# A change to a kernel

A Trainium2 kernel in Tile. Each change is traced through the code before it is run; then its result is given, and at the end why.

## The inputs

From the reference program:

~~~python
D_MODEL = 1024
BATCH = 1
SEQ = 2048
DEPTH = 1
DEC_BATCH = 1
DEC_SEQ = 32
PAST_LEN = 1024
CHUNK = 64
BAND_CHUNKS = 8
WINDOW_A = BAND_CHUNKS * CHUNK
H_A = 8
HD_A = 64
MAX_REL = 128
H_B = 4
DK_B = 64
DV_B = 128
GK_RANK = 16
GK_NORM = 16.0
GLA_BLOCK = 16
D_FF = 2816
CONV_W = 3
EPS = 1e-6
NEG_INF = -1e30
W_A = H_A * HD_A
W_BK = H_B * DK_B
W_BV = H_B * DV_B
IN_SIZES = (W_A, W_A, W_A, W_BK, W_BK, W_BV, W_BV, GK_RANK, D_MODEL, D_MODEL)
D_IN = 3 * W_A + 2 * W_BK + 2 * W_BV + GK_RANK + 2 * D_MODEL
kernel_name = 'hybrid_chunkband_gla_convffn_step'
_drawn_inputs = setup_inputs
def setup_inputs(seed: int = 0) -> dict:
    key = jax.random.key(seed)
    ks = jax.random.split(key, 26)
    kv_rows = min(WINDOW_A, PAST_LEN)
    def nrm(k, shape, scale):
        return jax.random.normal(k, shape, jnp.float32) * scale
    return {
        'x_prompt': nrm(ks[0], (BATCH, SEQ, D_MODEL), 1.0),
        'x_sample': nrm(ks[1], (DEC_BATCH, DEC_SEQ, D_MODEL), 1.0),
        'cache_k_a': nrm(ks[2], (DEPTH, DEC_BATCH, kv_rows, H_A, HD_A), 1.0),
        'cache_v_a': nrm(ks[3], (DEPTH, DEC_BATCH, kv_rows, H_A, HD_A), 1.0),
        'state_gla': nrm(ks[4], (DEPTH, DEC_BATCH, H_B, DK_B, DV_B), 1.0),
        'state_conv': nrm(ks[5], (DEPTH, DEC_BATCH, CONV_W - 1, 2 * D_FF), 1.0),
        'c_prompt': nrm(ks[6], (BATCH, D_MODEL), 1.0),
        'c_sample': nrm(ks[7], (DEC_BATCH, D_MODEL), 1.0),
        'w_ada': nrm(ks[8], (DEPTH, D_MODEL, 6 * D_MODEL), 0.5 * D_MODEL ** -0.5),
        'b_ada': nrm(ks[9], (DEPTH, 6 * D_MODEL), 0.01),
        'g_pre_mix': 1.0 + nrm(ks[10], (DEPTH, D_MODEL), 0.05),
        'g_post_mix': 1.0 + nrm(ks[11], (DEPTH, D_MODEL), 0.05),
        'g_pre_ffn': 1.0 + nrm(ks[12], (DEPTH, D_MODEL), 0.05),
        'g_post_ffn': 1.0 + nrm(ks[13], (DEPTH, D_MODEL), 0.05),
        'w_in': nrm(ks[14], (DEPTH, D_MODEL, D_IN), D_MODEL ** -0.5),
        'w_gk2': nrm(ks[15], (DEPTH, GK_RANK, W_BK), GK_RANK ** -0.5),
        'b_gk': nrm(ks[16], (DEPTH, W_BK), 0.1),
        'rel_bias': nrm(ks[17], (DEPTH, H_A, 2 * MAX_REL + 1), 0.5),
        'g_gla': 1.0 + nrm(ks[18], (DEPTH, DV_B), 0.05),
        'w_br_a': nrm(ks[19], (DEPTH, W_A, D_MODEL), W_A ** -0.5),
        'w_br_b': nrm(ks[20], (DEPTH, W_BV, D_MODEL), W_BV ** -0.5),
        'w_out': nrm(ks[21], (DEPTH, D_MODEL, D_MODEL), D_MODEL ** -0.5),
        'w_up': nrm(ks[22], (DEPTH, D_MODEL, 2 * D_FF), D_MODEL ** -0.5),
        'w_dw': nrm(ks[23], (DEPTH, CONV_W, 2 * D_FF), CONV_W ** -0.5),
        'b_dw': nrm(ks[24], (DEPTH, 2 * D_FF), 0.01),
        'w_down': nrm(ks[25], (DEPTH, D_FF, D_MODEL), D_FF ** -0.5),
    }
def setup_inputs(seed=0):
    import zlib
    import numpy as np
    out = dict(_drawn_inputs(seed))
    spreads = {}
    factors = {'g_post_mix': 4.072, 'g_post_ffn': 3.934, 'rel_bias': 3.326, 'g_gla': 3.955, 'b_dw': 8.0}
    for name, (base, spread) in spreads.items():
        noise = np.random.default_rng([zlib.crc32(name.encode()), seed]).standard_normal(out[name].shape)
        drawn = base * np.exp(spread * noise) if base else spread * noise
        out[name] = __import__('jax').numpy.asarray(drawn.astype(out[name].dtype))
    for name, factor in factors.items():
        out[name] = (out[name] * factor).astype(out[name].dtype)
    return out
~~~

## The kernel

This version passes the check below. Parts that the changes do not touch are left out, as marked.

~~~python
from contextlib import ExitStack
import numpy as np
import concourse.bass as bass
import concourse.tile as tile
from concourse import mybir
from concourse.masks import make_identity
from concourse._compat import with_exitstack
F32 = mybir.dt.float32
F32R = mybir.dt.float32r
U8 = mybir.dt.uint8
AF = mybir.ActivationFunctionType
OP = mybir.AluOpType
AX = mybir.AxisListType
PSUM = bass.MemoryType.PSUM
DRAM = bass.MemoryType.DRAM
D = 1024
KD = 8
TP, TS = 2048, 32
T = TP + TS
NT = 17
HA, HD = 8, 64
FF = 2816
MF = 22
EPS = 1e-6
NEG = -1e30
NCOL = 1552
NB = 416
ND = 260
WIN = 5136
def rows_of(t):
    return 128 if t < 16 else TS
def dap(ap, offset, dims):
    return bass.AP(tensor=ap.tensor, offset=ap.offset + offset, ap=dims)
def f32(ap):
    return ap.bitcast(F32)
def parts(c0, n):
    out = []
    if c0 < TP:
        out.append((0, min(n, TP - c0), 0))
    if c0 + n > TP:
        out.append((max(0, TP - c0), n, 1))
    return out
@with_exitstack
def encoder_step(ctx: ExitStack, tc: tile.TileContext, I, O):
    nc = tc.nc
    def pool(st, name, bufs=1, **kw):
        return st.enter_context(tc.tile_pool(name=name, bufs=bufs, reuse_waits="tile", **kw))
    def split(hi, lo, src, keep=False):
        i = nc.scalar.activation(hi, src, AF.Copy)
        if keep:
            tc.keep_in_program_order(i)
        nc.vector.tensor_sub(lo, src, f32(hi))
    def mm3(out, terms, first=True, last=True):
        n = len(terms)
        for i, (ah, al, bh, bl) in enumerate(terms):
            nc.tensor.matmul(out, ah, bh, start=first and i == 0, stop=False)
            nc.tensor.matmul(out, ah, bl, start=False, stop=False)
            nc.tensor.matmul(out, al, bh, start=False, stop=last and i == n - 1)
    ctx.enter_context(tc.manual_schedule(engines={mybir.EngineType.PE}))
    consts = pool(ctx, "consts")
    dram = ctx.enter_context(tc.tile_pool(name="dram", bufs=1, space=DRAM))
    ident = consts.tile([128, 128], F32, name="ident")
    make_identity(nc, ident)
    eps = consts.tile([128, 1], F32, name="eps")
    nc.vector.memset(eps, EPS)
    onef = consts.tile([128, 128], F32, name="onef")
    nc.vector.memset(onef, 1.0)
    ones = consts.tile([128, 128], F32R, name="ones")
    nc.vector.tensor_copy(ones, onef)
    mod = consts.tile([128, 6, KD, 2], F32, name="mod")
    bada = consts.tile([128, 6, KD], F32, name="bada")
    gch = consts.tile([128, 4, KD], F32, name="gch")
    sc = consts.tile([128, KD, 2], F32, name="sc")
    ct = consts.tile([128, KD, 2], F32, name="ct")
    nc.sync.dma_start(ct, I["cT"])
    nc.sync.dma_start(bada, I["b_ada"])
    nc.sync.dma_start(gch, I["g_ch"])
    nc.scalar.activation(sc, ct, AF.Sigmoid)
    nc.vector.tensor_mul(sc, sc, ct)
    def ln_exp_table():
        tc.keep_in_program_order(nc.scalar.preload_act_table_set("natural_log_exp_and_others"))
    qs = dram.tile([HA, 128, T], F32, name="qs")
    ks = dram.tile([HA, 128, T], F32, name="ks")
    qbT = dram.tile([256, T], F32, name="qbT")
    kbT = dram.tile([256, T], F32, name="kbT")
    sgT = dram.tile([2048, T], F32, name="sgT")
    vn = dram.tile([T, NCOL], F32, name="vn")
    nbD = dram.tile([HA, 128, 256], F32, name="nbD")
    modD = dram.tile([2, 4 * D], F32, name="modD")
    yaT = dram.tile([512, T], F32, name="yaT")
    ybT = dram.tile([512, T], F32, name="ybT")
# ... lines 92 to 97 stand in the diff
        nc.vector.tensor_add(m, src, bada[:, v, ks_].unsqueeze(2).to_broadcast([128, n, 2]))
        g = {1: 0, 2: 1, 4: 2, 5: 3}.get(v)
        if g is not None:
            gg = gch[:, g, ks_].unsqueeze(2).to_broadcast([128, n, 2])
            nc.vector.scalar_tensor_tensor(m, m, 1.0 if v in (1, 4) else 0.0, gg, op0=OP.add, op1=OP.mult)
    def rstd_bcast(pl, pps, tag, s, n, w, bufs=1):
        sh = pl.tile([128, w], F32R, name="sh", tag="sh")
        sl = pl.tile([128, w], F32R, name="sl", tag="sl")
        split(sh[:, :n], sl[:, :n], s)
        def finish():
            p = pps.tile([128, 512], F32, name="pst", tag=tag)
            nc.tensor.matmul(p[:, :n], ones, sh[:, :n], start=True, stop=False)
            nc.tensor.matmul(p[:, :n], ones, sl[:, :n], start=False, stop=True)
            r0 = pl.tile([128, w], F32, name="rst0", tag="sh")
            t = pl.tile([128, w], F32, name="rstt", tag="sl")
            r = pl.tile([128, w], F32, name="rstd", tag="rstd", bufs=bufs)
            nc.scalar.activation(r0[:, :n], p[:, :n], AF.Ln, bias=eps, scale=1.0 / D)
            nc.scalar.activation(r0[:, :n], r0[:, :n], AF.Exp, scale=-0.5)
            nc.vector.scalar_tensor_tensor(t[:, :n], p[:, :n], D * EPS, r0[:, :n], op0=OP.add, op1=OP.mult)
            nc.vector.scalar_tensor_tensor(t[:, :n], t[:, :n], -0.5 / D, r0[:, :n], op0=OP.mult, op1=OP.mult)
            nc.vector.scalar_tensor_tensor(r[:, :n], t[:, :n], 1.5, r0[:, :n], op0=OP.add, op1=OP.mult)
            return r[:, :n]
        return finish
    w_in = I["w_in"]
    TA = 4 * NB
    arena = pool(ctx, "arena")
    hA = [arena.tile([128, KD, TA], F32R, name=f"hA{x}") for x in range(2)]
    hB = []
    def h_at(x, k, c0, n):
        return hA[x][:, k, c0:c0 + n] if c0 < TA else hB[x][:, k, c0 - TA:c0 - TA + n]
    ar2 = ctx.enter_context(ExitStack())
    mix = ctx.enter_context(ExitStack())
    psm = pool(mix, "psm", bufs=2, space=PSUM)
    def w_pieces(wp, c0, n, w, kp, wr=2):
        hi = wp.tile([128, KD, w], F32R, name="wh", tag="wh")
        lo = wp.tile([128, KD, w], F32R, name="wl", tag="wl")
        def piece(kk):
            raw = wp.tile([128, kp, w], F32, name="wr", tag="wr", bufs=wr)
            nc.sync.dma_start(raw[:, :, :n], dap(w_in, kk * 128 * WIN + c0, [[WIN, 128], [128 * WIN, kp], [1, n]]))
            nc.scalar.activation(hi[:, kk:kk + kp, :n], raw[:, :, :n], AF.Copy)
            nc.vector.tensor_sub(lo[:, kk:kk + kp, :n], raw[:, :, :n], f32(hi[:, kk:kk + kp, :n]))
        return (hi, lo), [lambda kk=kk: piece(kk) for kk in range(0, KD, kp)]
    def load_w(wp, c0, n, w, kp, wr=2):
        hl_, steps = w_pieces(wp, c0, n, w, kp, wr)
        for f in steps:
            f()
        return hl_
    def t_evac(stg, kind, c, b, p):
        cols = slice(NB * b, NB * b + NB)
        if kind in "qk":
            qh = stg.tile([128, NB], F32R, name="qh", tag="qh")
            ql = stg.tile([128, NB], F32R, name="ql", tag="ql")
            if kind == "q":
                nc.scalar.activation(qh, p, AF.Copy, scale=0.125)
                nc.vector.scalar_tensor_tensor(ql, p, 0.125, f32(qh), op0=OP.mult, op1=OP.subtract)
            else:
                split(qh, ql, p)
            dst = qs if kind == "q" else ks
            for x, r0, q_ in ((qh, 0, nc.scalar), (ql, 64, nc.sync)):
# ... lines 157 to 166 left out
        if kind == "g":
            nc.scalar.activation(x, p, AF.Tanh, scale=0.5)
            dst = sgT
        elif kind == "Q":
            nc.scalar.activation(x, p, AF.Copy, scale=0.125)
            dst = qbT
        else:
            nc.vector.tensor_copy(x, p)
            dst = kbT
# ... lines 176 to 178 left out
    NH = 208
    late_w = {}
    with ExitStack() as st:
# ... lines 182 to 195 left out
        XK = {}
        POOL = {2: (1, 3, 5, 7)}
        def prep_load(hb, q_=nc.sync):
# ... lines 199 to 203 left out
        def prep_stats(hb, add):
            sq = pp.tile([128, 2, NH], F32, name="sq", tag="sq", bufs=2)
# ... lines 206 to 259 left out
        first = [("Q", 1536), ("K", 1792)]
        w0, steps = zip(*[w_pieces(wp, c0, 256, 272, 2, 2) for _, c0 in first])
# ... lines 262 to 266 left out
            return [psx.tile([128, 512], F32, name="px", tag="px") for _ in range(4)]
# ... lines 268 to 276 left out
        r0 = fin0()
# ... lines 278 to 329 left out
        f3 = fins.pop(3)()
# ... lines 331 to 392 left out
            acc = wa.tile([128, 2, 512], F32, name="acc", tag="acc")
# ... lines 394 to 443 left out
        def side():
            yield from bias_tables()
            for blk in range(4, 12):
                yield from mod_late(blk)
            yield
            yield from mod_turn()
        side_ = side()
        n_chunks = [(512, 2048), (768, 2304), (1024, 2560), (1280, 2816), (0, 1024), (256, 1280)]
        for x, (c0, w0_) in enumerate(n_chunks):
# ... lines 453 to 468 left out
        for x, (kind, c, c0) in enumerate(chunks):
# ... lines 470 to 483 left out
        for _ in range(n):
# ... lines 485 to 545 left out
            ah = gp.tile([128, 256], F32R, name="ah", tag="ah")
            al = gp.tile([128, 256], F32R, name="al", tag="al")
# ... lines 548 to 609 left out
            po = pO.tile([128, 4, 128], F32, name="po", tag="po")
# ... lines 611 to 660 left out
        def step(gen):
            if gen is not None:
                next(gen, None)
# ... lines 664 to 698 left out
    SEG = 348
    W = SEG + 2
    def area(a, at, k, n):
        return a[:, at:at + k * n].rearrange("p (k n) -> p k n", k=k)
    def gates_of(dp, b, m):
        sg = dp.tile([128, 2, ND], F32, name="sgd", tag="sgd", bufs=4)
        for x, (src, r0) in enumerate(((sgT, 128 * m), (mbT, 128 * m))):
# ... lines 706 to 716 left out
        return hi, lo, [gates_of(dp, b, m) for m in range(3)]
    with ExitStack() as st:
# ... lines 719 to 724 left out
        psY = pool(att_st, "psY", space=PSUM)
# ... lines 726 to 760 left out
                def values():
                    nc.scalar.activation(vs[:, :, 0, :], vr, AF.Copy)
                    nc.gpsimd.tensor_sub(vs[:, :, 1, :], vr, f32(vs[:, :, 0, :]))
# ... lines 764 to 857 left out
            py = psY.tile([128, 256], F32, name="py", tag="py")
# ... lines 859 to 876 left out
                    def values(kt_):
                        return Vg[kt_ // 4][1][:, kt_ % 4].rearrange("p a d -> p (a d)")
# ... lines 879 to 892 left out
            ya = at_.tile([64, 256], F32, name="ya", tag="ya", bufs=2)
# ... lines 894 to 901 left out
        fA, fB = [[x.rearrange("p k t -> p (k t)") for x in h] for h in (hA, hB)]
# ... lines 903 to 925 left out
        def raw_y(src, n, b):
            out = []
            for k, tag in ((0, "wh"), (2, "wl")):
                raw = wt.tile([128, KD, 128], F32R, name="ybr", tag=tag)
                raw = f32(raw.rearrange("p a b -> p (a b)")[:, :2 * n]).rearrange("p (k n) -> p k n", k=2)
# ... lines 931 to 943 left out
        def branch_b():
            was = iter([(k, half) for half in range(2) for k in range(4)])
            for b in range(5):
                cols = slice(NB * b, NB * b + NB)
                for m in range(KD):
                    ms = slice(128 * m, 128 * m + 128)
                    if b == 0 and m in (0, 2, 4):
                        load_wb(m // 2 + 1)
                    if b < 4 and m == 2:
                        raws = raw_y(ybT, NB, b + 1)
                    if b < 4 and m == 4:
                        split_y(yb_[b + 1], raws)
                    if b == 4 and m == 1:
                        raws = raw_y(yaT, ND, 0)
# ... lines 958 to 964 left out
                    wh, wl = [x[:, :, 128 * (m % 2):128 * (m % 2) + 128] for x in wb_[m // 2]]
                    for k in range(4):
                        mm3(p[:, :NB], [(wh[:, k], wl[:, k], yb_[b][0][:, k], yb_[b][1][:, k])],
                            first=k == 0, last=k == 3)
# ... lines 969 to 982 left out
        def ustep(u):
            if u is not None:
                next(u)
# ... lines 986 to 994 left out
        whole = (3 * left + sum(own)) / len(units)
        due = 0.0
        for x, (h, g) in enumerate(units):
# ... lines 998 to 1006 left out
            events.sort(key=lambda e: e[0])
            for _, gen in events:
                if gen is not None:
                    next(gen, None)
            for _ in cur:
                pass
        att_st.close()
        pX = pool(ctx, "mhl", side="right")
        mhl = pX.tile([128, 12 * W], F32R, name="mhl", tag="mhl")
        mh, ml = area(mhl, 0, KD, ND), area(mhl, KD * ND, KD, ND)
        fp0 = pool(ctx, "ff0", side="right")
        s1 = ctx.enter_context(ExitStack())
        dp = pool(s1, "dD1", side="right")
        loads = block_loads(dp, 0, ya_)
        pull(filler, 1 << 20)
    mix.close()
    psX = pool(ctx, "psX", bufs=2, space=PSUM)
    psY = pool(ctx, "psY", bufs=3, space=PSUM)
    psR = pool(ctx, "psR", space=PSUM)
    s3 = ctx.enter_context(ExitStack())
    d3 = pool(s3, "dD3")
    ln_exp_table()
    def last_weights():
        raws = []
        for k in range(4, KD):
            if k % 2 == 0:
                raw = d3.tile([128, KD, ND], F32, name="wq", tag="oD", bufs=2).rearrange("p k n -> p (k n)")
            raws.append(raw[:, D * (k % 2):D * (k % 2) + D])
            nc.sync.dma_start(raws[-1], I["w_out"][128 * k:128 * k + 128, :])
        for k in range(4, KD):
            for c in range(0, D, 256):
                split(wo_[0][k][:, c:c + 256], wo_[1][k][:, c:c + 256], raws[k - 4][:, c:c + 256])
                yield
    def merge(b, loads, step, each=lambda m: None):
        hi, lo, sgs = loads
        for m in range(KD):
            ms = slice(128 * m, 128 * m + 128)
            each(m)
# ... lines 1045 to 1051 stand in the diff
            nc.scalar.activation(mh[:, m], sg[:, 0], AF.Copy, scale=0.5)
            nc.vector.scalar_tensor_tensor(ml[:, m], sg[:, 0], 0.5, f32(mh[:, m]), op0=OP.mult, op1=OP.subtract)
            if m < KD - 2 and m % 2 == 0:
                step()
    def project(b, step):
        t0 = ND * b
        o = d3.tile([128, KD, ND], F32, name="oD", tag="oD", bufs=2)
        sa = d3.tile([128, ND], F32, name="sa", tag="sa")
        def mms(p, m, ks_):
            ms = slice(128 * m, 128 * m + 128)
            mm3(p[:, :ND], [(wo_[0][k][:, ms], wo_[1][k][:, ms], mh[:, k], ml[:, k]) for k in ks_],
                first=ks_[0] == 0, last=ks_[-1] == KD - 1)
        head = [psY.tile([128, 512], F32, name="po", tag="po") for _ in range(3)]
        for k in range(KD - 1):
            next(rest, None)
            for m, p in enumerate(head):
                mms(p, m, [k])
        for m in range(KD):
            if m < 3:
                p = head[m]
                mms(p, m, [KD - 1])
            else:
                p = psY.tile([128, 512], F32, name="po", tag="po")
                mms(p, m, range(KD))
            nc.scalar.copy(o[:, m], p[:, :ND])
            if m == 0:
                nc.scalar.activation(sa, p[:, :ND], AF.Square)
            else:
                sq = d3.tile([128, ND], F32, name="sqD", tag="sqD", bufs=2)
                nc.scalar.activation(sq, p[:, :ND], AF.Square)
                nc.vector.tensor_add(sa, sa, sq)
            step()
            if m >= 2:
                step()
        return norms(t0, o, rstd_bcast(d3, psR, "pr", sa, ND, ND))
    def norms(t0, o, fin):
        def load(m):
            xt = d3.tile([128, ND], F32, name="xD", tag="xD", bufs=3)
            nc.sync.dma_start(xt, I["xT"][128 * m:128 * m + 128, t0:t0 + ND])
            return xt
        xs = [load(m) for m in range(2)]
        yield
        yield
        r = fin()
        sa = d3.tile([128, ND], F32, name="sa2", tag="sa2")
        for m in range(KD):
            if m + 2 < KD:
                xs.append(load(m + 2))
            for a, e, s in parts(t0, ND):
                nc.vector.scalar_tensor_tensor(o[:, m, a:e], o[:, m, a:e], mod[:, 2, m, s:s + 1], r[:, a:e],
                                               op0=OP.mult, op1=OP.mult)
            nc.gpsimd.tensor_add(o[:, m], o[:, m], xs[m])
            if m == 0:
                nc.scalar.activation(sa, o[:, m], AF.Square)
            else:
                sq = d3.tile([128, ND], F32, name="sqD", tag="sqD", bufs=2)
                nc.scalar.activation(sq, o[:, m], AF.Square)
                nc.vector.tensor_add(sa, sa, sq)
            nc.sync.dma_start(x1T[128 * m:128 * m + 128, t0:t0 + ND], o[:, m])
            if m < KD - 1:
                yield
        fin = rstd_bcast(d3, psR, "pr", sa, ND, ND)
        yield
        yield
        yield
        yield
        r = fin()
        for m in range(KD):
            h2 = d3.tile([128, ND], F32, name="h2", tag="h2", bufs=2)
            mul = nc.gpsimd if m % 2 else nc.vector
            mul.tensor_mul(h2, o[:, m], r)
            for a, e, s in parts(t0, ND):
# ... lines 1124 to 1136 stand in the diff
            for _ in range(2):
                next(rest, None)
    for b in range(NBLK - 1):
        merge(b, loads, step, each)
        loads = block_loads(dp, b + 1)
# ... lines 1142 to 1374 stand in the diff
    t = np.arange(128)[None, :]
    inter = s <= t
    end = s > t
    def level(w):
        mid = t // (2 * w) * (2 * w) + w
        return np.where(t >= mid, (s >= mid) & (s <= t), (s > t) & (s < mid))
    mid = t // 32 * 32 + 15
    diag = np.where(t > mid, (s > mid) & (s <= t), 0.0) - np.where(t < mid, (s > t) & (s <= mid), 0.0)
    cmat = np.concatenate([x.astype(np.float32) for x in (inter, end, level(64), level(32), diag)], axis=1)
    cmask = ((s // 32 == t // 32) & (s <= t)).astype(np.float32)
    return cmat, cmask
_OUTS = {"yT": (1024, 2080), "k_aT": (512, 544), "v_a": (544, 512), "gla_prompt": (256, 128),
         "gla_sample": (256, 128), "conv": (128, 44, 4)}
def kernel(**inputs):
    import concourse.bacc as bacc
    from concourse.bass_utils import run_bass_kernel_spmd
    a = {k: np.asarray(v) for k, v in inputs.items()}
    h = {k: a[k][0] for k in ("w_ada", "w_in", "w_br_a", "w_br_b", "w_out", "w_up", "w_down", "g_gla")}
    h["xT"] = np.concatenate([a["x_prompt"][0], a["x_sample"][0]], 0).T
# ... lines 1394 to 1407 left out
    arrays, I, O = {}, {}, {}
    for k, v in h.items():
        v = np.ascontiguousarray(v)
        arrays[f"in_{k}_dram"] = v
        I[k] = nc.dram_tensor(f"in_{k}_dram", v.shape, mybir.dt.from_np(v.dtype), kind="ExternalInput").ap()
    for k, shape in _OUTS.items():
        O[k] = nc.dram_tensor(f"out_{k}_dram", shape, F32, kind="ExternalOutput").ap()
    with tile.TileContext(nc) as tc:
        encoder_step(tc, I, O)
    r = run_bass_kernel_spmd(nc, [arrays], core_ids=[0]).results[0]
    r = {k: r[f"out_{k}_dram"] for k in _OUTS}
    y = np.ascontiguousarray(r["yT"].T)
    k = np.ascontiguousarray(r["k_aT"].T).reshape(544, 8, 64)
    v = r["v_a"].reshape(544, 8, 64)
    conv = np.ascontiguousarray(r["conv"].transpose(2, 1, 0)).reshape(4, 5632)
    gla = [r[x].reshape(1, 1, 4, 64, 128) for x in ("gla_prompt", "gla_sample")]
    return (y[None, :2048], y[None, 2048:], k[None, None, :512], v[None, None, :512], gla[0], conv[None, None, :2],
            k[None, None, 512:], v[None, None, 512:], gla[1], conv[None, None, 2:])
~~~

## The check

Each version is built for the chip and then run in the instruction-level simulator with its race detector on. The run must end, and the outputs must be finite and agree with the reference within bounds. A version can fail by a data race, a semaphore race, a deadlock, NaN or inf, wrong values, a read of memory that it has not written, or a refusal by the build. The simulator fills memory that was never written with NaN and refuses most reads of bytes that still belong to an earlier tile. Tile gives a tile its slot at its first write; tiles of one tag take their slots in the order in which the code first writes them, while other ready work may be reordered; a deadlock over slots is found when the kernel is built.

## Change 1, to the kernel above

~~~diff
--- before.py
+++ after.py
@@ -92,6 +92,8 @@
     mbT = dram.tile([D, T], F32, name="mbT")
     x1T = dram.tile([D, T], F32, name="x1T")
     h2T = dram.tile([D, T], F32, name="h2T")
+    hT = dram.tile([3, 4, 512, 350], F32, name="hT")
+    actD = dram.tile([3, MF, 128, 2, 348], F32, name="actD")
     def mod_finish(v, k0, n, src):
         ks_ = slice(k0, k0 + n)
         m = mod[:, v, ks_, :]
@@ -1045,7 +1047,9 @@
             if m + 3 < KD:
                 sgs.append(gates_of(dp, b, m + 3))
             sg = sgs[m]
-            p = psX.tile([128, 512], F32, name="px", tag=f"x{m % 2}")
+            if m % 2 == 0:
+                ad = psX.tile([128, 2, 512], F32, name="ad", tag="ad")
+            p = ad[:, m % 2]
             mm3(p[:, :ND], [(wa_[0][k][:, ms], wa_[1][k][:, ms], hi[:, k], lo[:, k]) for k in range(4)])
             nc.vector.scalar_tensor_tensor(sg[:, 0], sg[:, 0], 1.0, p[:, :ND], op0=OP.add, op1=OP.mult)
             nc.gpsimd.tensor_add(sg[:, 0], sg[:, 0], sg[:, 1])
@@ -1124,13 +1128,56 @@
                 nc.scalar.activation(h2[:, a:e], h2[:, a:e], AF.Identity, bias=mod[:, 3, m, s:s + 1],
                                      scale=mod[:, 4, m, s:s + 1])
             nc.sync.dma_start(h2T[128 * m:128 * m + 128, t0:t0 + ND], h2)
+            if m == KD - 1:
+                ndone[0] += 1
             if m % 2:
                 yield
     NBLK = T // ND
     queue = []
+    ndone = [0]
+    lens = (SEG, SEG, SEG - 2, SEG - 2, SEG - 2, SEG - 2)
+    segs = [(sum(lens[:i]), n) for i, n in enumerate(lens)]
+    WP = (W, W - 2, W)
+    def load_h(raw, pieces, w):
+        for x, k, i in pieces:
+            t0 = segs[i][0]
+            rows = h2T[128 * k:128 * k + 128, :]
+            r = raw[:, x]
+            if i == 0:
+                nc.gpsimd.memset(r[:, 0:2], 0.0)
+                nc.sync.dma_start(r[:, 2:w], rows[:, 0:w - 2])
+            elif i < 5:
+                nc.sync.dma_start(r[:, 0:w], rows[:, t0 - 2:t0 - 2 + w])
+            else:
+                o = TP - t0 + 2
+                nc.sync.dma_start(r[:, 0:o], rows[:, t0 - 2:TP])
+                nc.gpsimd.memset(r[:, o:o + 2], 0.0)
+                nc.sync.dma_start(r[:, o + 2:o + 2 + TS], rows[:, TP:T])
+    def h_tile():
+        return fp0.tile([128, 2, W], F32, name="ht", tag="ht", bufs=3)
+    def sums(p):
+        w = WP[p]
+        for j in range(4):
+            x, y = h_tile(), h_tile()
+            load_h(x, [(0, j, 2 * p), (1, j, 2 * p + 1)], w)
+            load_h(y, [(0, 4 + j, 2 * p), (1, 4 + j, 2 * p + 1)], w)
+            yield
+            x0, x1, y0, y1 = x[:, 0, :w], x[:, 1, :w], y[:, 0, :w], y[:, 1, :w]
+            nc.gpsimd.tensor_sub(x0, x1, x0)
+            nc.gpsimd.tensor_sub(x1, y1, x1)
+            nc.gpsimd.tensor_sub(y1, y1, x0)
+            nc.gpsimd.tensor_sub(y0, y0, y1)
+            for i, v in ((0, x), (2, y)):
+                nc.sync.dma_start(dap(hT, ((4 * p + i) * 512 + 128 * j) * W, [[W, 128], [512 * W, 2], [1, w]]), v[:, :, :w])
+            yield
+    sumq = [(3, sums(0)), (6, sums(1)), (8, sums(2))]
+    def sum_step():
+        while sumq and ndone[0] >= sumq[0][0] and next(sumq[0][1], 1) == 1:
+            sumq.pop(0)
     def step():
         while queue and next(queue[0], 1) == 1:
             queue.pop(0)
+        sum_step()
     rest = last_weights()
     def each(m):
         if m >= 2:
@@ -1142,233 +1189,358 @@
         queue.append(project(b, step))
     merge(NBLK - 1, loads, step)
     s1.close()
-    lens = (SEG, SEG, SEG - 2, SEG - 2, SEG - 2, SEG - 2)
-    segs = [(sum(lens[:i]), n) for i, n in enumerate(lens)]
-    fp = pool(ctx, "ff", side="right")
+    ffst = ctx.enter_context(ExitStack())
+    fp = pool(ffst, "ff", side="right")
     cw = fp0.tile([128, 44, 4], F32, name="cw")
     stT = fp0.tile([128, 44, 2], F32, name="stT")
     uc = fp0.tile([128, 44, 4], F32, name="uc")
     nc.sync.dma_start(cw, I["conv_w"])
     nc.sync.dma_start(stT, I["conv_st"])
-    H2 = [[area(fA[1], KD * W * (2 * i + x), KD, W) for x in range(2)] for i in range(2)]
-    WU = [[[area(fA[0], c + 1024 * (2 * x + y), KD, 128) for y in range(2)] for x in range(2)] for c in (9216, 4096)]
-    WD = [[a[:, c + D * y:c + D * y + D] for y in range(2)]
-          for a, c in ((fA[0], 0), (fA[0], 2048), (fA[1], 4 * KD * W))]
-    ACT = [mhl[:, 2 * W * i:2 * W * i + 2 * W].rearrange("p (y w) -> p y w", y=2) for i in range(6)]
-    def load_seg(i):
-        t0, n = segs[i]
-        last = t0 + n == T
-        hi, lo = H2[i % 2]
-        w = 2 + n + (2 if last else 0)
+    OPS = ("B11", "T2", "T1", "B21", "T3", "B22", "T4")
+    HP = [[area(a, c + 4 * W * x, 4, W) for x in range(2)]
+          for a, c in [(fA[1], 8 * W * i) for i in range(4)] + [(fA[0], 8 * W * i) for i in range(4)]
+          + [(fB[0], 0), (fB[1], 0)]]
+    HB = {"B11": (0, 0), "B21": (4, 0), "B22": (4, 1)}
+    HT = {"T1": 0, "T3": 1, "T4": 2, "T2": 3}
+    HO = {}
+    def load_ops(todo):
+        raws = {}
+        def load(i):
+            p, x, j = todo[i]
+            w = WP[p]
+            raws[i] = raw = h_tile()
+            if x in HB:
+                k, s = HB[x]
+                load_h(raw, [(y, k + j + y, 2 * p + s) for y in range(2)], w)
+            else:
+                nc.sync.dma_start(raw[:, :, :w], dap(hT, ((4 * p + HT[x]) * 512 + 128 * j) * W,
+                                                     [[W, 128], [128 * W, 2], [1, w]]))
+        todo = [(p, x, j) for p, x in todo for j in (0, 2)]
+        load(0)
+        if len(todo) > 1:
+            load(1)
+        yield
+        for i, (p, x, j) in enumerate(todo):
+            if i + 2 < len(todo):
+                load(i + 2)
+            hi, lo = HO[p, x] = HP[(7 * p + OPS.index(x)) % 10]
+            w = WP[p]
+            split(hi[:, j:j + 2, :w], lo[:, j:j + 2, :w], raws.pop(i)[:, :, :w])
+            yield
+    RING = [(fA[0], 9216 + 1024 * i) for i in range(4)] + [(fB[1], 2048)] + [(fB[1], 1024 * i) for i in range(2)] \
+        + [(fB[0], 1024 * i) for i in range(3)] + [(fA[1], 11200 + 1024 * i) for i in range(2)]
+    LIVE = {}
+    def ring(key):
+        for a, c in RING:
+            if not any(x is a and abs(y - c) < 1024 for x, y in LIVE.values()):
+                LIVE[key] = a, c
+                RING.remove((a, c))
+                RING.append((a, c))
+                return [area(a, c + 512 * x, 4, 128) for x in range(2)]
+    f2 = None
+    ups = iter([(p, m) for p in range(3) for m in range(MF)])
+    RU, WO, srcs = [], {}, [fp]
+    def load_up():
+        for p, m in ups:
+            raws = []
+            src = srcs[-1]
+            srcs.insert(0, srcs.pop())
+            for x in range(2):
+                raw = src.tile([128, KD, 128], F32, name="wur", tag=f"wur{x}")
+                nc.sync.dma_start(raw, dap(I["w_up"], x * FF + 128 * m, [[2 * FF, 128], [128 * 2 * FF, KD], [1, 128]]))
+                raws.append(raw)
+            RU.append((p, m, raws))
+            break
+    def weights():
+        while RU:
+            p, m, (a, g) = RU.pop(0)
+            a11, a12, a21, a22 = a[:, 0:4], a[:, 4:8], g[:, 0:4], g[:, 4:8]
+            s = [fp.tile([128, 4, 128], F32, name=f"s{i}", tag=f"s{i}") for i in range(4)]
+            for x, y in (("A11", a11), ("S2", s[1]), ("S1", s[0]), ("A12", a12), ("S3", s[2]), ("S4", s[3]), ("A22", a22)):
+                if x == "A11":
+                    nc.gpsimd.tensor_add(s[0], a21, a22)
+                    nc.gpsimd.tensor_sub(s[1], s[0], a11)
+                elif x == "S1":
+                    nc.gpsimd.tensor_sub(s[2], a11, a21)
+                    nc.gpsimd.tensor_sub(s[3], a12, s[1])
+                hi, lo = WO[p, m, x] = ring((p, m, x))
+                nc.scalar.activation(hi, y, AF.Copy)
+                sub = nc.gpsimd if x == "A22" else nc.vector
+                sub.tensor_sub(lo, y, f32(hi))
+                if x == "A22":
+                    load_up()
+                yield
+    U3 = fp.tile([128, W], F32, name="u3")
+    def prod(out, p, m, x, y, first):
+        wh, wl = WO[p, m, x]
+        hi, lo = HO[p, y]
+        w = WP[p]
+        for k in range(4):
+            for i, (l_, r_) in enumerate(((wh, hi), (wh, lo), (wl, hi))):
+                nc.tensor.matmul(out[:, :w], l_[:, k], r_[:, k, :w], start=first and k == 0 and i == 0,
+                                 stop=k == 3 and i == 2, skip_group_check=True)
+        del LIVE[p, m, x]
+    def conv_outputs(u, c):
+        o = TP - segs[5][0] + 2
+        nc.vector.tensor_copy(u[:, o:o + 2], stT[:, c, :])
+        nc.vector.tensor_copy(uc[:, c, 0:2], u[:, o - 2:o])
+        nc.vector.tensor_copy(uc[:, c, 2:4], u[:, o + TS:o + TS + 2])
+    def conv(y, u, c, o):
+        nc.scalar.activation(y[:, :, :o], u[:, :, 2:2 + o], AF.Identity, bias=cw[:, c, 3:4], scale=cw[:, c, 2:3])
+        for j in (1, 0):
+            nc.vector.scalar_tensor_tensor(y[:, :, :o], u[:, :, j:j + o], cw[:, c, j:j + 1], y[:, :, :o],
+                                           op0=OP.mult, op1=OP.add)
+    def g_half(p, m, b, p1, ya):
+        w = WP[p]
+        o = w - 2
+        prod(b, p, m, "A22", "T4", False)
+        nc.vector.tensor_add(CG[:, 0, :w], b[:, :w], p1[:, 0, :w])
+        conv(YG, CG, m + MF, o)
+        nc.vector.tensor_mul(ya[:, :, :o], ya[:, :, :o], YG[:, :, :o])
+        nc.sync.dma_start(actD[p, m, :, :, :o], ya[:, :, :o])
+    def up(p, m, prev, side):
+        w = WP[p]
+        o = w - 2
+        ad = psX.tile([128, 2, 512], F32, name="ad", tag="ad")
+        p1, ya = P1[m % 2], YA[m % 2]
+        prod(ad[:, 0], p, m, "A11", "B11", True)
+        nc.scalar.copy(p1[:, 0, :w], ad[:, 0, :w])
+        side()
+        if prev:
+            g_half(*prev)
+        side()
+        b = psY.tile([128, 512], F32, name="po", tag="po")
+        prod(b, p, m, "S2", "T2", True)
+        nc.vector.tensor_add(U2[:, 0, :w], b[:, :w], p1[:, 0, :w])
+        side()
+        prod(ad[:, 1], p, m, "S1", "T1", True)
+        nc.scalar.copy(P5[:, 0, :w], ad[:, 1, :w])
+        side()
+        prod(ad[:, 0], p, m, "A12", "B21", False)
+        side()
+        prod(b, p, m, "S3", "T3", False)
+        nc.vector.tensor_add(U3[:, :w], b[:, :w], p1[:, 0, :w])
+        nc.gpsimd.tensor_add(CG[:, 1, :w], U3[:, :w], P5[:, 0, :w])
+        if p == 2:
+            conv_outputs(CG[:, 1], m + MF)
+        side()
+        prod(ad[:, 1], p, m, "S4", "B22", False)
+        nc.vector.tensor_add(ad[:, 1, :w], ad[:, 1, :w], U2[:, 0, :w])
+        if p == 2:
+            conv_outputs(ad[:, 1], m)
+        conv(ya, ad, m, o)
+        nc.scalar.activation(ya[:, :, :o], ya[:, :, :o], AF.Gelu_apprx_tanh)
+        side()
+        return p, m, b, p1, ya
+    AP_ = [(fA[1], i) for i in range(3, 8)] + [(fA[0], i) for i in range(9)] + [(fB[0], 0), (fB[0], 1)] \
+        + [(fB[1], 0), (fB[1], 1)] + [(fA[1], i) for i in (0, 1, 2, 8)]
+    AO, WD = {}, {}
+    def load_acts(p):
+        o = WP[p] - 2
+        raws = {}
         def load(k):
-            raw = fp0.tile([128, W], F32, name="h2r", tag="h2r", bufs=4)
-            rows = h2T[128 * k:128 * k + 128, :]
-            if t0 == 0:
-                nc.gpsimd.memset(raw[:, 0:2], 0.0)
-                nc.sync.dma_start(raw[:, 2:2 + n], rows[:, 0:n])
-            elif not last:
-                nc.sync.dma_start(raw[:, 0:2 + n], rows[:, t0 - 2:t0 + n])
-            else:
-                o = TP - t0 + 2
-                nc.sync.dma_start(raw[:, 0:o], rows[:, t0 - 2:TP])
-                nc.gpsimd.memset(raw[:, o:o + 2], 0.0)
-                nc.sync.dma_start(raw[:, o + 2:o + 2 + TS], rows[:, TP:T])
-            return raw
-        def steps():
-            raws = [load(k) for k in range(3)]
+            if k < MF:
+                raws[k] = h_tile()
+                nc.sync.dma_start(raws[k][:, :, :o], actD[p, k, :, :, :o])
+        load(0)
+        load(1)
+        yield
+        for k in range(MF):
+            load(k + 2)
+            a, i = AP_[k]
+            hi, lo = AO[p, k] = [a[:, 4 * SEG * i + 2 * SEG * x:4 * SEG * i + 2 * SEG * (x + 1)]
+                                 .rearrange("p (s w) -> p s w", s=2) for x in range(2)]
+            split(hi[:, :, :o], lo[:, :, :o], raws.pop(k)[:, :, :o])
             yield
-            for k in range(KD):
-                if k + 3 < KD:
-                    raws.append(load(k + 3))
-                nc.scalar.activation(hi[:, k, :w], raws[k][:, :w], AF.Copy)
-                sub = nc.gpsimd if i < 2 and k % 2 else nc.vector
-                sub.tensor_sub(lo[:, k, :w], raws[k][:, :w], f32(hi[:, k, :w]))
+    def down_weights():
+        RING[:] = [(fr, 1024 * i) for i in range(5)]
+        todo = [(p, m, q) for p in range(3) for m in range(KD) for q in range(3)]
+        raws = []
+        def load():
+            if todo:
+                p, m, q = todo.pop(0)
+                n = min(8, MF - 8 * q)
+                raw = f2.tile([128, KD, 128], F32, name="wdr", tag=f"wur{nraw[0] % 2}")
+                nraw[0] += 1
+                nc.sync.dma_start(raw[:, :n], dap(I["w_down"], 1024 * q * D + 128 * m, [[D, 128], [128 * D, n], [1, 128]]))
+                raws.append((p, m, q, n, raw))
+        nraw = [0]
+        load()
+        load()
+        while raws:
+            p, m, q, n, raw = raws.pop(0)
+            for j in range(0, n, 4):
+                e = min(4, n - j)
+                key = p, m, 2 * q + j // 4
+                place = ring(key)
+                while not place:
+                    yield
+                    place = ring(key)
+                hi, lo = WD[key] = place
+                split(hi[:, :e], lo[:, :e], raw[:, j:j + e])
+                if j + 4 >= n:
+                    load()
                 yield
-        return (hi, lo, t0, w, last), steps()
-    ups = iter([m for _ in range(3) for m in range(MF)])
-    downs = iter([m for _ in range(3) for m in range(MF)])
-    RU, RD, DW, nwd = [], [], {}, [0]
-    def load_up():
-        for m in ups:
-            for x in range(2):
-                raw = fp.tile([128, KD, 128], F32, name="wur", tag="wur", bufs=2)
-                nc.sync.dma_start(raw, dap(I["w_up"], x * FF + 128 * m, [[2 * FF, 128], [128 * 2 * FF, KD], [1, 128]]))
-                RU.append((raw, WU[m % 2][x]))
-            break
-    def split_up(keep=False):
-        if RU:
-            raw, w = RU.pop(0)
-            split(w[0], w[1], raw, keep)
-    def load_down():
-        for m in downs:
-            raw = fp.tile([128, D], F32, name="wdr", tag="wdr", bufs=2)
-            nc.sync.dma_start(raw, I["w_down"][128 * m:128 * m + 128, :])
-            RD.append((m, raw))
-            break
-    def split_down():
-        m, raw = RD.pop(0)
-        DW[m] = w = WD[nwd[0] % 4]
-        nwd[0] += 1
-        split(w[0], w[1], raw)
-    def conv_outputs(p, c, o):
-        nc.vector.tensor_copy(p[:, o:o + 2], stT[:, c, :])
-        nc.vector.tensor_copy(uc[:, c, 0:2], p[:, o - 2:o])
-        nc.vector.tensor_copy(uc[:, c, 2:4], p[:, o + TS:o + TS + 2])
-    pending = []
-    AS, nact = {}, [0]
-    f2 = None
-    def up(m, si, H, side=lambda: None):
-        hi, lo, t0, n, last = H[si]
-        ys = []
-        o = n - 2
-        for x in range(2):
-            c = m + MF * x
-            wh, wl = WU[m % 2][x]
-            p = psX.tile([128, 512], F32, name="px", tag=f"x{x}")
-            mm3(p[:, :n], [(wh[:, k], wl[:, k], hi[:, k, :n], lo[:, k, :n]) for k in range(KD)])
-            if last:
-                conv_outputs(p, c, TP - t0 + 2)
-            y = fp.tile([128, W], F32, name=f"y{x}", tag=f"y{x}", bufs=2)
-            nc.scalar.activation(y[:, :o], p[:, 2:n], AF.Identity, bias=cw[:, c, 3:4], scale=cw[:, c, 2:3])
-            nc.vector.scalar_tensor_tensor(y[:, :o], p[:, 1:n - 1], cw[:, c, 1:2], y[:, :o],
-                                           op0=OP.mult, op1=OP.add)
-            nc.vector.scalar_tensor_tensor(y[:, :o], p[:, 0:n - 2], cw[:, c, 0:1], y[:, :o],
-                                           op0=OP.mult, op1=OP.add)
-            ys.append(y)
-            side()
-        nc.scalar.activation(ys[0][:, :o], ys[0][:, :o], AF.Gelu_apprx_tanh)
-        nc.vector.tensor_mul(ys[0][:, :o], ys[0][:, :o], ys[1][:, :o])
-        a = AS[m, si] = ACT[nact[0] % 8]
-        nact[0] += 1
-        split(a[:, 0, :o], a[:, 1, :o], ys[0][:, :o])
-        side()
-    def down(g, si, H, side=lambda: None):
-        ms = (2 * g, 2 * g + 1)
-        final = g == MF // 2 - 1
-        hi, lo, t0, n, last = H[si]
-        o = n - 2
-        ac = ACC[si]
-        for m in range(KD):
-            cs = slice(128 * m, 128 * m + 128)
-            p = psY.tile([128, 512], F32, name="po", tag="po")
-            mm3(p[:, :o], [(DW[k][0][:, cs], DW[k][1][:, cs], AS[k, si][:, 0, :o], AS[k, si][:, 1, :o])
-                           for k in ms])
-            if g == 0:
-                nc.scalar.copy(ac[:, m, :o], p[:, :o])
-            else:
-                nc.vector.tensor_add(ac[:, m, :o], ac[:, m, :o], p[:, :o])
-            if final:
-                if m == 0:
-                    sa = f2.tile([128, W], F32, name="saF", tag="saF")
-                    nc.scalar.activation(sa[:, :o], ac[:, m, :o], AF.Square)
-                else:
-                    sq = f2.tile([128, W], F32, name="sqF", tag="sqF", bufs=3)
-                    nc.scalar.activation(sq[:, :o], ac[:, m, :o], AF.Square)
-                    nc.vector.tensor_add(sa[:, :o], sa[:, :o], sq[:, :o])
-                for a, e, t, s in token_cols(t0, o, last):
-                    nc.scalar.activation(ac[:, m, a:e], ac[:, m, a:e], AF.Copy, scale=mod[:, 5, m, s:s + 1])
-            side()
-        if final:
-            pending.append(post(rstd_bcast(f2, psR, "pr", sa[:, :o], o, W), ac, o, t0, last))
-    def token_cols(t0, o, last):
-        if last:
-            e = TP - t0
-            return [(0, e, t0, 0), (e + 2, o, TP, 1)]
-        return [(0, o, t0, 0)]
-    def post(fin, ac, o, t0, last):
-        cols = token_cols(t0, o, last)
-        def rows(dst, m):
-            return [dap(dst, 128 * m * T + t, [[T, 128], [128 * T, 2], [1, e - a]]) for a, e, t, s in cols]
-        def x1_load(m):
-            x1 = f2.tile([128, 2, W], F32, name="x1", tag="x1", bufs=4)
-            for (a, e, t, s), src in zip(cols, rows(x1T, m)):
-                nc.sync.dma_start(x1[:, :, a:e], src)
-            return x1
-        xs = [x1_load(m) for m in range(0, KD, 2)]
-        for _ in range(4):
-            yield
-        ln_exp_table()
-        r = fin()
-        for _ in range(2):
-            yield
-        for m in range(KD):
-            x = xs[m // 2]
-            i = nc.vector.tensor_mul(ac[:, m, :o], ac[:, m, :o], r)
-            tc.keep_in_program_order(i)
-            for a, e, t, s in cols:
-                add = nc.vector if last and m % 2 else nc.gpsimd
-                add.tensor_add(ac[:, m, a:e], ac[:, m, a:e], x[:, m % 2, a:e])
-            if m % 2:
-                for (a, e, t, s), dst in zip(cols, rows(O["yT"], m - 1)):
-                    nc.sync.dma_start(dst, ac[:, m - 1:m + 1, a:e])
-            if m < KD - 1:
-                yield
-    def stepper(q, n=1):
-        def run():
-            for _ in range(n):
-                while q and next(q[0], 1) == 1:
-                    q.pop(0)
-        return run
-    hq = []
-    hstep = stepper(hq)
-    H = []
-    for i in range(2):
-        h, steps = load_seg(i)
-        H.append(h)
-        hq.append(steps)
-    hstep()
+    def all_weights():
+        yield from weights()
+        yield from down_weights()
+    wq = all_weights()
     load_up()
-    hq.insert(1, (split_up(True) for _ in range(2)))
+    hq = [load_ops([(0, x) for x in OPS[:4]])]
+    def hstep():
+        while hq and next(hq[0], 1) == 1:
+            hq.pop(0)
+    early = [5]
     def first():
         step()
         hstep()
+        if early[0]:
+            early[0] -= 1
+            next(wq)
     queue.append(project(NBLK - 1, first))
-    load_up()
-    load_down()
-    for sb in range(3):
-        def side():
-            if sb == 0:
+    for _ in range(2):
+        next(wq)
+    hq.append(load_ops([(0, x) for x in OPS[4:]]))
+    while hq:
+        hstep()
+    work = pX.tile([128, 12 * W], F32, name="work", tag="mhl")
+    def mhl_area(i, n):
+        return work[:, W * i:W * i + W * n].rearrange("p (x w) -> p x w", w=W)
+    def mhl_flat(c):
+        return work[:, c:c + 2 * SEG].rearrange("p (x w) -> p x w", w=SEG)
+    YA = [mhl_area(0, 2), mhl_area(2, 2)]
+    CG, YG = mhl_area(4, 2), mhl_area(6, 2)
+    P1 = [mhl_area(8, 1), mhl_area(9, 1)]
+    P5, U2 = mhl_area(10, 1), mhl_area(11, 1)
+    prev = None
+    for p in range(3):
+        for m in range(MF):
+            def side():
                 step()
-            hstep()
-            stepper(pending)()
-        for m in range(MF):
-            split_up()
-            split_up()
-            load_up()
-            split_down()
-            load_down()
-            if m < MF - 1:
-                for si in range(2):
-                    while m == 0 and len(hq) > 1 - si:
-                        hstep()
-                    up(m, si, H, side)
-                if sb == 0 and m == 2:
-                    while queue:
-                        step()
-                    s3.close()
-                    ar2.close()
-                    f2 = pool(ctx, "ff2")
-                    ACC = [f2.tile([128, KD, W], F32, name=f"acc{i}") for i in range(2)]
-                    more = f2.tile([128, 4 * W], F32R, name="act2")
-                    WD.append([fA[0][:, 8192:8192 + D], f2.tile([128, D], F32R, name="wd3")])
-                    ACT += [area(more, 2 * W * i, 2, W) for i in range(2)]
-                ready = 1 if sb == 0 and m < 4 else 0
-                if m >= 2 and m % 2 == ready and m < MF - 2:
-                    for si in range(2):
-                        down(m // 2 - 1, si, H)
-        nH = []
-        for si in range(2):
-            up(MF - 1, si, H, side)
-            if sb < 2:
-                h, steps = load_seg(2 * sb + 2 + si)
-                nH.append(h)
-                hq.append(steps)
-            down(MF // 2 - 2 + si, 0, H, side)
-        for g in (2, 1):
-            down(MF // 2 - g, 1, H, side)
-        H = nH
+                next(wq, None)
+                hstep()
+            if p < 2:
+                if m in (14, 16, 18):
+                    hq.append(load_ops([(p + 1, OPS[(m - 14) // 2])]))
+                elif m == MF - 1:
+                    hq.append(load_ops([(p + 1, x) for x in OPS[3:]]))
+            prev = up(p, m, prev, side)
+            if p == 0 and f2 is None and not queue:
+                s3.close()
+                f2 = pool(ctx, "ff2")
+                fr = f2.tile([128, 5 * 1024], F32R, name="ring")
+                RING[:] = [(fr, 1024 * i) for i in range(5)] + [(fA[0], 11200 + 1024 * i) for i in range(2)] \
+                    + [(fA[1], 11200 + 1024 * i) for i in range(2)]
+                srcs.append(f2)
+                load_up()
+            if p == 2 and m == MF - 2:
+                hq.append(load_acts(0))
+    g_half(*prev)
+    ffst.close()
+    f3 = pool(ctx, "f3", side="right")
+    S2 = 2 * SEG
+    acc_ = f3.tile([128, 4, 2, SEG], F32, name="acc")
+    ACC = [acc_[:, m] for m in range(4)] + [mhl_flat(S2 * m) for m in range(4)]
+    sa, sq, rs = [f3.tile([128, 2, SEG], F32, name=x) for x in ("saF", "sqF", "rsF")]
+    sh, sl = [a[:, 9 * 2 * S2:9 * 2 * S2 + S2].rearrange("p (s w) -> p s w", s=2) for a in fA]
+    ln_exp_table()
+    def cols_of(p):
+        t0 = segs[2 * p][0]
+        if p < 2:
+            return [(0, t0, WP[p] - 2, 2, 0)]
+        t1 = segs[5][0]
+        return [(0, t0, SEG - 2, 1, 0), (SEG, t1, TP - t1, 1, 0), (SEG + TP - t1 + 2, TP, TS, 1, 1)]
+    def post(p):
+        o = WP[p] - 2
+        cols = cols_of(p)
+        def move(x, dst, m, load):
+            for a, t, n, k, s in cols:
+                d = dap(dst, 128 * m * T + t, [[T, 128], [n, k], [1, n]])
+                if k == 2:
+                    y = x[:, :, :n]
+                else:
+                    y = x[:, a // SEG:a // SEG + 1, a % SEG:a % SEG + n]
+                nc.sync.dma_start(*((y, d) if load else (d, y)))
+        places = [mhl_flat(S2 * (4 + i)) for i in range(2)]
+        if p == 2:
+            for _ in range(3):
+                x = h_tile()[:, :, :SEG]
+                nc.gpsimd.memset(x[:, :, SEG - 2:], 0.0)
+                nc.gpsimd.memset(x[:, 1, cols[2][0] - SEG - 2:cols[2][0] - SEG], 0.0)
+                places.append(x)
+        xs = {}
+        def x1_load(m):
+            if m < KD:
+                xs[m] = places[m % len(places)]
+                move(xs[m], x1T, m, True)
+        for m in range(len(places)):
+            x1_load(m)
+        split(sh[:, :, :o], sl[:, :, :o], sa[:, :, :o])
+        for _ in range(3):
+            yield
+        for s in range(2):
+            q = psY.tile([128, 512], F32, name="po", tag="po")
+            nc.tensor.matmul(q[:, :o], ones, sh[:, s, :o], start=True, stop=False)
+            nc.tensor.matmul(q[:, :o], ones, sl[:, s, :o], start=False, stop=True)
+            r0, t = sq[:, s, :o], rs[:, s, :o]
+            nc.scalar.activation(r0, q[:, :o], AF.Ln, bias=eps, scale=1.0 / D)
+            nc.scalar.activation(r0, r0, AF.Exp, scale=-0.5)
+            nc.vector.scalar_tensor_tensor(t, q[:, :o], D * EPS, r0, op0=OP.add, op1=OP.mult)
+            nc.vector.scalar_tensor_tensor(t, t, -0.5 / D, r0, op0=OP.mult, op1=OP.mult)
+            nc.vector.scalar_tensor_tensor(t, t, 1.5, r0, op0=OP.add, op1=OP.mult)
+            yield
+        for m in range(KD):
+            a = ACC[m]
+            if p < 2:
+                nc.vector.scalar_tensor_tensor(a[:, :, :o], a[:, :, :o], mod[:, 5, m, 0:1], rs[:, :, :o],
+                                               op0=OP.mult, op1=OP.mult)
+            else:
+                af, rf = [x.rearrange("p s w -> p (s w)") for x in (a, rs)]
+                e = cols[2][0]
+                for c0, c1, s in ((0, e, 0), (e, S2, 1)):
+                    nc.vector.scalar_tensor_tensor(af[:, c0:c1], af[:, c0:c1], mod[:, 5, m, s:s + 1], rf[:, c0:c1],
+                                                   op0=OP.mult, op1=OP.mult)
+            add = nc.vector if p == 2 and m % 2 else nc.gpsimd
+            add.tensor_add(a[:, :, :o], a[:, :, :o], xs[m][:, :, :o])
+            move(a, O["yT"], m, False)
+            x1_load(m + len(places))
+            yield
+    pending = []
+    def pend():
+        while pending and next(pending[0], 1) == 1:
+            pending.pop(0)
+    for p in range(3):
+        o = WP[p] - 2
+        for m in range(KD):
+            if m == KD - 1 and p < 2:
+                hq.append(load_acts(p + 1))
+            ad = psX.tile([128, 2, 512], F32, name="ad", tag="ad")
+            for k in range(MF):
+                while (p, k) not in AO:
+                    hstep()
+                while (p, m, k // 4) not in WD:
+                    next(wq)
+                wh, wl = WD[p, m, k // 4]
+                ah, al = AO[p, k]
+                for s in range(2):
+                    mm3(ad[:, s, :o], [(wh[:, k % 4], wl[:, k % 4], ah[:, s, :o], al[:, s, :o])],
+                        first=k == 0, last=k == MF - 1)
+                if k % 4 == 3 or k == MF - 1:
+                    del LIVE[p, m, k // 4]
+                    next(wq, None)
+                if m == KD - 1:
+                    hstep()
+                if k % 2:
+                    pend()
+            x = sq if m else sa
+            nc.scalar.activation(x[:, :, :o], ad[:, :, :o], AF.Square)
+            nc.scalar.copy(ACC[m][:, :, :o], ad[:, :, :o])
+            if m:
+                nc.vector.tensor_add(sa[:, :, :o], sa[:, :, :o], sq[:, :, :o])
+        pending.append(post(p))
+        pend()
     while pending:
-        stepper(pending)()
+        pend()
     nc.sync.dma_start(O["conv"], uc)
 def _shape_constants():
     s = np.arange(128)[:, None]
~~~

### Trace

**Step 1. The hunks in order.**
- Two DRAM tiles: `hT` [3,4,512,350] and `actD` [3,22,128,2,348].
- `merge`: PSUM tags `x0`/`x1` become one two-bank tile `ad`.
- `norms` counts blocks in `ndone`. `sums(p)` reads `h2T` and writes `hT`, through tag `ht` (3 slots, pool `ff0`). `step()` also runs `sum_step()`.
- The up projection becomes a seven-product scheme: operands in `HP` (areas of `fA`, `fB`), weights in `RING`, temporaries in `work` (tag `mhl`). `ar2.close()` is gone.
- Activations go through `actD`. `down` becomes full 22-term accumulations in `ad`, weights in `fr`. `post` is rewritten with pool `f3`.

**Step 2. PSUM.** `psX` holds 2 slots of 2 banks, `psY` 3, `psR` 1: 8 banks. In `merge`, m=0 uses bank 0 of `ad` and m=1 bank 1; each has its own `start`. The count fits exactly.

**Step 3. Are `sums` reads of `h2T` ahead of their writes?** Segment starts are 0, 348, 696, 1042, 1388, 1734. Pair 0 ends at 696 ≤ 3·260; pair 1 at 1388 ≤ 6·260; pair 2 needs 2080 = 8·260. `ndone[0] += 1` follows the m=7 store. Segment 5: o = 316, so columns 0:316, 316:318 (memset) and 318:350 make 350. Segment 4 loads 1386:1736, two spare tokens, all written. Pair 0's sums need nine resumptions after block 2, long before the last projection. Pair 1's begin in the last step of block 6's projection, and the rest come in the last merge and projection. Pair 2's come in the first few `up` calls, before p=1 m=14.

**Step 4. Is the algebra right?** x0 = B12−B11 (T1), x1 = B22−B12 (T3), y1 = B22−T1 (T2), y0 = B21−T2. The last is the negative of the usual T4, so `A22`·T4 is added. `HT` indices 0, 1, 2, 3 match the stores at i=0 (T1, T3) and i=2 (T4, T2). Bank 0 of `ad` = A11B11+A12B21. Bank 1 = S1T1+S4B22+U2, with U2 = S2T2+p1. CG[1] = S2T2+S3T3+p1+P5; CG[0] = S2T2+S3T3+A22T4+p1. With S1=A21+A22, S2=S1−A11, S3=A11−A21, S4=A12−S2, these are the four blocks.

**Step 5. Accumulation bits.** Only each bank's first product has `start`; `A12`, `S3`, `S4`, `A22` come with `first=False`, and the reads between them do not alter the bits. The Trainium skill allows a synchronised read of a partial sum mid-group; VectorE and ScalarE writes leave has_written alone. The VectorE add into bank 1 comes after its last product and has one PSUM input. Tile orders same-bank pairs.

**Step 6. Does an operand load overwrite one still needed?** `HP[(7p+i) % 10]`: p=0 takes 0..6, p=1 takes 7,8,9,0,1,2,3. At m=21 `OPS[3:]` is queued. Side 1 of `up(0,21)` only loads. Sides 2–3 write HP0 (B11, used before side 1). Sides 4–5 write HP1 (T2, used before side 3). Sides 6–7 write HP2 (T1, used before side 4). HP3 (B21) is written in `up(1,0)`. The new T4 is ready before `g_half` in `up(1,1)`. p=2 takes 4..9,0 with the same pattern. This closes on program order.

**Step 7. Can `ring` return None in `weights`?** Seven pieces exist before `up(0,0)`. Each of seven products deletes one and each of seven sides adds one; the peak is 8. The first ring has 12 places, the later one 9. At the switch 8 old pieces are live and 5 `fr` places are free. By the sixth side only S4 and A22 remain old; they are neighbours in the old ring, so they cannot block both `fA[0]` and `fA[1]` places. Afterwards one old A22 at 11264 blocks two places, leaving 7 for the 7 new ones; then A11 frees one before the next side. It never runs dry.

**Step 8. Early ring places against `wo_`.** Five pieces are written during the last projection: `fA[0]` 9216..13312 and `fB[1]` 2048. The old code already wrote that `fA[0]` range and `fA[1]` 0..11200 there. Where `wo_` lies in `fB` is left out; the sixth place onward comes after `project`. `fB` itself outlives this, since `ar2` is not closed.

**Step 9. Tag `ht`, 3 slots, two users.** Take the order A0, A1, x, y, A2. y needs the release of A0 or A1, which is that tile's split; A2 can take the slot that the other of these two splits frees; A3 can take the one that A2's split frees, or x's, whose release needs y loaded. No edge returns to y. `load_acts` holds three at most. No cycle.

**Step 10. Activation areas.** `load_acts(0)` starts in `up(2,21)`: k=0..4 go to `fA[1]` 4176..11136, where p=2 holds nothing; k=5 overwrites HP4 (B11) at side 7, after its product. T4 (HP0) is used by `g_half(*prev)` before k=18 arrives. For p+1 at m=7, the split at step k overwrites place k−1, already multiplied. `sh`/`sl` sit at 12528..13224, clear of all places.

**Step 11. Down weights.** q=2 has n=6, giving key pieces 4 and 2 for k//4 = 4 and 5. Five `fr` places, freed at k%4==3 or k=21; a full ring yields and retries. Order is that of use, so the `while` ends.

**Step 12. `post`.** The first `pend()` splits `sa` before its next write. Steps at k=5, 7 use `sq`; `ACC[0]` is finished at k=9 and rewritten after k=21; m=7 at the next k=1. For p=2, `af` spans 696 written columns. The `h_tile` places have their gaps memset; places in `work` hold finite values from the loads of p=0 and p=1. Sample output starts at 348+316, 32 wide: exactly 696.

**Step 13. Conv state.** o=316: state in 316:318, tails 314:316 and 348:350, within w=350, after `U2` is added.

**Step 14. Space at `f3`.** Arena 106496, `hB` 26624 (taken as 416 columns; the allocation is left out), printed consts 2400, `f2` 20480+8192, `mhl` 16800, `ff0` 8448+1760, `f3` 11136+8352: 210688 of about 212,800. With `d3` (29312) and `ff` (17792): 209632. Both fit, narrowly; the merge phase grows by 2816 and `dp` is partly unseen.

**Step 15. Forecast.** No printed line gives a fault. The riskiest access is the split of next-pair operands into `HP` during m=21, closed by the side order of step 6. Space and the hidden `wo_` layout are what remains; a pass is expected.

Verdict before the run: it passes the check (chance of passing: 82 in 100).

### Result

The version passed the check. It also gave the right result on a Trainium2 chip.

## Why change 1 passed

A near version read memory that it had not written, or went out of bounds:

~~~text
RuntimeError: Attempt to read data for sbuf tensor ht_35342 (id: 3392) accessed memory that's potentially conflicting with
  - ht_34024 (line 1157, id: 3366)
~~~

From that version to this one (the hunks that bear on the fault; 8 others are left out):

~~~diff
--- before.py
+++ after.py
@@ -1457,5 +1464,9 @@
         places = [mhl_flat(S2 * (4 + i)) for i in range(2)]
         if p == 2:
-            places += [h_tile()[:, :, :SEG] for _ in range(3)]
+            for _ in range(3):
+                x = h_tile()[:, :, :SEG]
+                nc.gpsimd.memset(x[:, :, SEG - 2:], 0.0)
+                nc.gpsimd.memset(x[:, 1, cols[2][0] - SEG - 2:cols[2][0] - SEG], 0.0)
+                places.append(x)
         xs = {}
         def x1_load(m):
~~~

The tightest place is the last `post(2)`. There `add.tensor_add(a[:, :, :o], a[:, :, :o], xs[m][:, :, :o])` reads 2 × 348 columns, but `cols_of(2)` loads only 346 columns at 0, 314 at 348 and 32 at 664. Columns 346:348 of the first half and 314:316 of the second get no load.

In the two `mhl_flat` places those columns hold data that earlier loads wrote into the same `work` tile. The three `h_tile()` places are new tiles in slots that other tiles used. Two lines fill them before the loads: `nc.gpsimd.memset(x[:, :, SEG - 2:], 0.0)` and the memset of `x[:, 1, cols[2][0] - SEG - 2:cols[2][0] - SEG]`, which is 314:316. The rule is in the check's text: most reads of bytes that still belong to an earlier tile are refused.

The near version had `places += [h_tile()[:, :, :SEG] for _ in range(3)]` without the memsets. Its message names a read of one `ht` tile against an older `ht`, which fits these gaps; that the reader is the add is likely, since the message does not name the instruction. The 8 other hunks are not printed here.

The trace in hindsight. The forecast was right. Step 12 decided it: "The `h_tile` places have their gaps memset", with the sample columns ending at 696.

Step 7 is false in "one old A22 at 11264 blocks two places". `norms` yields 17 times and `up` has seven sides, so, if only the last block's `norms` is still queued, the switch follows `up(0,2)`. The old pieces for m=3 then take ring entries 9, 10, 11, 0, 1, 2, 3, so A22 sits at 12288 and blocks only 12224. Eight new places remain, and the step's conclusion holds.

Step 8 is also false in "`fA[1]` 0..11200 there". The old `hstep` ran once before the last projection and 14 times in it, which is 9 steps of segment 0, two `split_up` and 4 steps of segment 1. Of segment 1 only k = 0 to 2 were split there, so the writes to `fA[1]` ended at column 9450 and the rest came after the projection. Step 8 rested on the left-out `wo_` layout and step 14 on left-out pools. The pass settles both for this build.

To carry over. When a compute instruction reads a whole rectangle of a tile that separate loads fill in pieces, list the columns no load covers. If the tile is a new one in a reused slot, find the write that covers them before the read.
